# A change to a kernel

A Trainium2 kernel in raw Bass. Each change is traced through the code before it is run; then its result is given, and at the end why.

## The inputs

From the reference program:

~~~python
D_MODEL = 1024
BATCH = 1
SEQ = 256
DEPTH = 2
HEAD_DIM = 64
ROPE_THETA = 500000.0
ROT_DIM = HEAD_DIM // 4
GRID_W = 64
EPS = 1e-6
NEG_INF = -1e30
QBLK = 128
A_HEADS = 3 * D_MODEL // (4 * HEAD_DIM)
A_WIDTH = A_HEADS * HEAD_DIM
A_PATTERNS = ((128, 1), (512, 4), (2048, 16))
B_GROUP_DIM = 64
B_GROUPS = D_MODEL // (4 * B_GROUP_DIM)
B_WIDTH = B_GROUPS * B_GROUP_DIM
B_CHUNK = 128
EVEN_IN = 3 * A_WIDTH + 2 * B_WIDTH
C_HEADS = D_MODEL // (2 * HEAD_DIM)
C_Q_RANK = D_MODEL // 4
C_KV_RANK = D_MODEL // 8
C_NOPE = HEAD_DIM
C_ROPE = HEAD_DIM // 2
C_V = HEAD_DIM
D_HEADS = D_MODEL // (2 * HEAD_DIM)
D_KV_HEADS = 2
D_GROUP = D_HEADS // D_KV_HEADS
D_THETA = 10000.0
ODD_IN = C_Q_RANK + C_KV_RANK + C_ROPE + (D_HEADS + 2 * D_KV_HEADS) * HEAD_DIM
N_EXPERTS = 16
EC_FACTOR = 2
EXPERT_FF = 512
N_Q_HEADS = 8
N_KV_HEADS = 2
GROUP = N_Q_HEADS // N_KV_HEADS
WINDOW = 128
ATTN_BLOCK = WINDOW
Q_WIDTH = N_Q_HEADS * HEAD_DIM
KV_WIDTH = N_KV_HEADS * HEAD_DIM
def setup_inputs(seed=0):
    out = dict(first_inputs(seed))
    for name, value in second_inputs(seed + 1).items():
        if name != "x":
            out[name + "_2"] = value
    return out
def setup_inputs(seed=0):
    import zlib
    import numpy as np
    out = dict(_drawn_inputs(seed))
    spreads = {}
    factors = {'even_gmlp_norm': 2.966,
     'even_b_spatial': 2.881,
     'odd_cq_norm': 8.0,
     'odd_ckv_norm': 8.0,
     'odd_dq_norm': 8.0,
     'odd_dk_norm': 8.0,
     'norm_ffn1_2': 4.677,
     'norm_mix_2': 3.495,
     'norm_ffn2_2': 5.541,
     'attn_sinks_2': 18.126,
     'conv_ln_g_2': 22.343,
     'conv_ln_b_2': 23.126,
     'gate_a_b_2': 51.319,
     'gate_x_b_2': 33.801,
     'norm_final_2': 22.141,
     'conv_b_b_2': 8.0,
     'lru_conv_b_2': 4.944,
     'rel_bias_2': 3.226}
    for name, (base, spread) in spreads.items():
        noise = np.random.default_rng([zlib.crc32(name.encode()), seed]).standard_normal(out[name].shape)
        drawn = base * np.exp(spread * noise) if base else spread * noise
        out[name] = jnp.asarray(drawn.astype(out[name].dtype))
    for name, factor in factors.items():
        out[name] = (out[name] * factor).astype(out[name].dtype)
    return out
~~~

## The kernel

This version passes the check below. Parts that the changes do not touch are left out, as marked.

~~~python
from contextlib import ExitStack
import concourse.bass as bass
import numpy as np
from concourse import mybir
F32 = mybir.dt.float32
F32R = mybir.dt.float32r
BF16 = mybir.dt.bfloat16
ACT = mybir.ActivationFunctionType
ALU = mybir.AluOpType
AX = mybir.AxisListType
P = 128
T = 256
NT = T // P
# ... lines 14 to 17 left out
EPS, LN_EPS = 1e-6, 1e-5
# ... lines 19 to 26 left out
HD = 64
A_HEADS, C_HEADS, G_HEADS, S_HEADS = 12, 8, 8, 8
C_DIM = 96
KW = 31
LW = 4
STAGES = [("a_in", 6), ("a_out", 2), ("moe0", 3 * E), ("c_in", 3), ("c_up", 1), ("c_out", 2), ("moe1", 3 * E),
          ("ffn0", 17), ("s_in", 4), ("s_out", 2), ("ffn1", 17), ("ffn2", 17), ("r_in", 4), ("r_gate", 1),
          ("r_out", 2), ("ffn3", 17)]
START, N_SLOTS = {}, 0
# ... lines 36 to 38 left out
PARAMS = [("gains", 10 * KD), ("router", 2 * KD * E), ("gmlp", 256), ("wsT", 4 * P), ("bs", 4), ("cgain", 3),
# ... lines 40 to 51 left out
SPAN = 512
def build(nc, stream, params, consts, buckets, final_rows, x_in, out, debug):
    ctx = ExitStack()
    with ctx:
# ... lines 56 to 71 left out
        stat = sb("stat", [P, 256])
        ones = sb("ones", [E, T])
        bank = [ctx.enter_context(nc.psum_tensor(f"bank{i}", [P, 512], F32)) for i in range(8)]
        spread = nc.dram_tensor("spread", [8, SPAN], F32)
# ... lines 76 to 96 left out
        TMP = 14848 - 3072
# ... lines 98 to 108 left out
        power_in = sem("power_in")
        power_out = sem("power_out")
        xn_done = [sem("xn0_done"), sem("xn1_done")]
        turned = sem("turned")
        turn_out = [sem("turn_out_act"), sem("turn_out_dve")]
        turn_src = sem("turn_src")
# ... lines 115 to 178 left out
        def step(eng, ins):
            ins.then_inc(dve_step, 1)
            dve_steps[0] += 1
            eng.wait_ge(dve_step, dve_steps[0])
        NORMS = [0, 1, 2, 3, 5, 6, 7, 8, 9, 10]
        FINALS = [4, 11]
        def norm_groups(q):
            groups = []
            for b in range(4):
                pieces = [(xn[:, t, (2 * b + kk) * P:(2 * b + kk + 1) * P], kk * T + t * P, P, P)
                          for kk in range(2) for t in range(NT)]
                outs = [(hT[:, 2 * b + kk, :], (P, kk * T, T), gains[:, q, 2 * b + kk:2 * b + kk + 1])
                        for kk in range(2)]
                groups.append((pieces, outs))
            return groups
        def cat_groups():
            groups = []
            for b in range(4):
                pieces = [(cat[:, t, (2 * b + kk) * P:(2 * b + kk + 1) * P], kk * T + t * P, P, P)
                          for kk in range(2) for t in range(NT)]
                groups.append((pieces, [(hT[:, 2 * b:2 * b + 2, :].rearrange("p a b -> p (a b)"), (P, 0, 512), None)]))
            return groups
        def pair_groups(blocks):
            groups = []
            for i in range(0, len(blocks), 2):
                pieces, outs = [], []
                for kk, (src, rows, dst) in enumerate(blocks[i:i + 2]):
                    pieces += [(src(t), kk * T + t * P, rows, P) for t in range(NT)]
                    outs.append((dst, (rows, kk * T, T), None))
                groups.append((pieces, outs))
            return groups
        uA = region(0, (NT, FF))
        qkA = region(5632, (12, T))
        A_GROUPS = pair_groups([(lambda t, b=b: uA[:, t, b * P:(b + 1) * P], P, qkA[:, b, :]) for b in range(12)])
        uC = region(0, (NT, 1280))
        upq = region(2560, (NT, 768))
        upkv = region(4096, (NT, D))
        qcT = region(6144, (C_HEADS, T))
        kcT = region(8192, (C_HEADS, T))
        dT = region(10240, (6, T))
        cT = region(TMP, (3, T))
        xnf = xn[:, :, :].rearrange("p a b -> p (a b)")
        kc = xnf[:, 0:1536].rearrange("p (t h c) -> p t h c", t=NT, h=C_HEADS)
        dkk = xnf[:, 1536:2048].rearrange("p (t h c) -> p t h c", t=NT, h=4)
        cg = pc("cgain")
        C1_GROUPS = [
            ([(uC[:, t, k * P:(k + 1) * P], k * T + t * P, P, P) for k in range(2) for t in range(NT)],
             [(cT[:, k, :], (P, k * T, T), cg[:, k:k + 1]) for k in range(2)]),
            ([(uC[:, t, 256:384], t * P, P, P) for t in range(NT)], [(cT[:, 2, :], (P, 0, T), cg[:, 2:3])]),
# ... lines 228 to 235 stand in the diff
        glu = region(1536, (4, T + KW - 1))
        gluf = W[:, 1536:1536 + 4 * (T + KW - 1)]
        gate_s = region(2680, (2, T))
        qkS = region(3192, (6, T))
        bias_s = region(4728, (S_HEADS, 2 * T))
        rows_s = region(TMP - 1024, (S_HEADS, 2 * T))
        conv_s = [cat[:, c // 2, 512 + (c % 2) * T:512 + (c % 2 + 1) * T] for c in range(4)]
        onehot = W[0:32, 8824:8824 + SPAN]
        off_mask = W[0:8, 9336:9336 + SPAN]
        spread_sb = W[0:8, 9848:9848 + SPAN]
        S1_GROUPS = pair_groups([(lambda t, b=b: uS[:, t, b * P:(b + 1) * P], P, qkS[:, b, :]) for b in range(4)]
                                + [(lambda t, b=b: dkk[:, t, 2 * b:2 * b + 2, :].rearrange("p a b -> p (a b)"), P,
                                    qkS[:, 4 + b, :]) for b in range(2)])
        gate_r = region(0, (KD, T))
        pad_r = region(2048, (KD, T + LW - 1))
        pad_rf = W[:, 2048:2048 + KD * (T + LW - 1)]
        rec = region(4120, (KD, T))
        dec = region(6168, (KD, T))
        inp = region(8216, (KD, T))
        tnh = region(10264, (KD, T))
        spare = pad_rf[:, 0:2048].rearrange("p (a b) -> p a b", a=KD)
        hsel = region(0, (GRP, KD, P))
        pick = region(4096, (NT, 512))
        pickg = region(5120, (NT, 512))
        putT = region(6144, (GRP, T))
        hcur = region(7168, (KD, P))
        pcur = region(8192, (T,))
        ybuf = region(8448, (D,))
        silu_e = region(9472, (2, P))
        act_e = region(9728, (2, P))
        actT_e = region(9984, (2, P))
        aff = region(10240, (NT, E))
        scan_a = W[0:E, 10272:10272 + T]
        scan_b = W[0:E, 10528:10528 + T]
        chosen = W[0:E, 10784:10784 + T]
        placed = W[0:E, 11040:11040 + T]
        top8 = W[0:E, 11296:11304]
        posT = region(11304, (NT, E))
        silu_f = region(2048, (2, T))
# ... lines 275 to 281 stand in the diff
            TURN_AT[name] = (len(TURNS), len(TURNS) + len(groups))
            TURNS += groups
        SPLIT_TURNS = ("n0", "cat_a", "n2", "cat_c", "n4", "cat_s", "n6", "n7", "n9")
        TURN_DONE, totals = [], {}
        for name, (first, end) in TURN_AT.items():
            for g in range(first, end):
                signal = turn_lo if name in SPLIT_TURNS else turn_out[g % 2]
                totals[signal.name] = totals.get(signal.name, 0) + 1
                TURN_DONE.append((signal, totals[signal.name]))
        def turn_pe(pe, name, lo=0, hi=None):
            first, end = TURN_AT[name]
            for g in range(first + lo, end if hi is None else first + hi):
                if g >= 4:
                    pe.wait_ge(*TURN_DONE[g - 4])
                for src, at, rows, cols in TURNS[g][0]:
                    last = nc.tensor.transpose(bank[g % 4][0:rows, at:at + cols], src, ident)
                last.then_inc(turned, 1)
        def turn_evac(eng, which, name):
            for g in range(*TURN_AT[name]):
                if g % 2 != which:
                    continue
                eng.wait_ge(turned, g + 1)
                for dst, (rows, at, n), gain in TURNS[g][1]:
                    src = bank[g % 4][0:rows, at:at + n]
                    if which == 0:
                        last = nc.scalar.activation(dst, src, ACT.Copy, scale=1.0 if gain is None else gain)
                    elif gain is None:
                        last = nc.vector.tensor_copy(dst, src)
                    else:
                        last = nc.vector.tensor_scalar(dst, src, gain, None, ALU.mult)
                last.then_inc(turn_out[which], 1)
        def split_evac(eng, which, name, j):
# ... lines 314 to 319 left out
            for kk in range(2):
                k = 2 * j + kk
                src, high = bank[g % 4][:, kk * T:(kk + 1) * T], hT_hi[:, k, :]
                gain = None if name.startswith("cat") else gains[:, int(name[1:]), k:k + 1]
                if which == 0:
                    last = nc.scalar.activation(high, src, ACT.Copy, scale=1.0 if gain is None else gain)
                elif gain is None:
                    last = nc.vector.tensor_tensor(low[:, k, :], src, high.bitcast(F32), ALU.subtract)
                else:
                    last = nc.vector.scalar_tensor_tensor(low[:, k, :], src, gain, high.bitcast(F32), ALU.mult,
# ... lines 330 to 343 left out
        STAGE_UNITS = {"a_in": 24, "a_out": 8, "c_in": 12, "c_out": 8, "ffn0": UNITS, "s_out": 8, "ffn1": UNITS,
                       "ffn2": UNITS, "ffn3": UNITS}
# ... lines 346 to 376 left out
        PROJ, PROJ_AT = [], {}
        SPLIT_PROJ = {"a_in": "n0", "a_out": "cat_a", "c_in": "n2", "c_out": "cat_c", "s_out": "cat_s"}
        def plain(n, width, last=True):
# ... lines 380 to 387 left out
        n = START["a_in"]
        stage("a_in", [plain(n + c, 512 if c < 5 else 256) for c in range(6)])
        stage("a_out", [plain(START["a_out"] + c, 512) for c in range(2)])
        n = START["c_in"]
        stage("c_in", [plain(n, 512), plain(n + 1, 512), plain(n + 2, 256)])
        n = START["c_up"]
        stage("c_up", [up(n, 2, 0, 0, 768, 512, False), up(n, 2, 0, 512, 768, 256, False),
# ... lines 395 to 407 left out
        def late_up(m):
            return PROJ_AT["c_up"][0] + 2 <= m < PROJ_AT["c_up"][1]
# ... lines 410 to 476 left out
        def split_proj(eng, which, name, dst=None, midway=None):
            first, end = PROJ_AT[name]
            part_of = split_low if which else split_high
            for j in range(4):
# ... lines 481 to 483 left out
                if j >= EARLY or name not in STAGE_AFTER.values():
                    part_of(eng, name, j)
            for m in range(first, end):
# ... lines 487 to 489 left out
                if dst is not None:
                    proj_copy_one(eng, m, which, dst(m - first))
# ... lines 492 to 500 left out
        def proj_copy_one(eng, m, t, dst):
            proj_out(eng, m, t)
            src = proj_bank(m, t)[:, 0:PROJ[m][4]]
            if t == 0:
                nc.scalar.activation(dst, src, ACT.Copy).then_inc(proj_free[t], 1)
            else:
                nc.vector.tensor_copy(dst, src).then_inc(proj_free[t], 1)
        def proj_copy(eng, name, t, dst):
            first, end = PROJ_AT[name]
            for m in range(first, end):
                proj_copy_one(eng, m, t, dst(m - first))
        def projected(eng, name):
            m = PROJ_AT[name][1] - 1
            eng.wait_ge(proj_free[0], freed(m, 0))
            eng.wait_ge(proj_free[1], freed(m, 1))
        def residual_add(v, name):
            first, end = PROJ_AT[name]
            for m in range(first, end):
                for t in range(NT):
                    early = m == end - 1 and t == 0 and split_stage(m) is not None
                    if early:
                        v.wait_ge(tail_done, TAILS.index(name) + 1)
                    else:
                        proj_out(v, m, t)
                    xs = x[:, t, (m - first) * 512:(m - first + 1) * 512]
                    add = nc.vector.tensor_tensor(xs, proj_bank(m, t)[:, :], xs, ALU.add)
                    if early:
                        add.then_inc(x_half, 1)
                    else:
                        add.then_inc(x_ready if m == end - 1 and t == 1 else proj_free[t], 1)
        X_SOURCE = [(x_loaded, 16), (x_ready, 1), (scatter_added, 4), (x_ready, 2), (scatter_added, 8), (x_ready, 3),
                    (x_ready, 4), (x_ready, 5), (x_ready, 6), (x_ready, 7), (x_ready, 8), (x_ready, 9)]
# ... lines 533 to 541 stand in the diff
            squares = W[:, D:2 * D]
            nc.scalar.activation(squares, x[:, 0, :], ACT.Square, accum_out=stat[:, SS:SS + 1]).then_inc(sq_done, 1)
            if name in STAGE_AFTER:
                act.wait_ge(*X_SOURCE[p])
                for u in range(EARLY):
                    split_high(act, STAGE_AFTER[name], u)
            if name is not None:
                act.wait_ge(power_out, POWERS[name] + 1)
                nc.scalar.activation(xn[:, 0, :], x[:, 0, :], ACT.Copy, scale=stat[:, RS:RS + 1]).then_inc(xn_done[0], 1)
        def power_pool(pool, name, src, dst, w):
            pool.wait_ge(power_in, POWERS[name] + 1)
            nc.gpsimd.tensor_tensor(stat[:, dst:dst + w], stat[:, src:src + w], cc("half")[:, 0:w],
                                    ALU.pow).then_inc(power_out, 1)
        def norm_root(v, p, name):
            v.wait_ge(*X_SOURCE[p])
            nc.vector.tensor_tensor_reduce(xn[:, 1, :], x[:, 1, :], x[:, 1, :], 1.0, 0.0, ALU.mult, ALU.add,
                                           stat[:, SS + 1:SS + 2]).then_inc(sq_done, 1)
            v.wait_ge(sq_done, 2 * (p + 1))
            nc.vector.tensor_scalar(stat[:, MS:MS + 2], stat[:, SS:SS + 2], 1.0 / D, EPS, ALU.mult,
                                    ALU.add).then_inc(power_in, 1)
            v.wait_ge(power_out, POWERS[name] + 1)
        def norm_dve(v, p, q):
            norm_root(v, p, f"n{q}")
            nc.vector.tensor_scalar(xn[:, 1, :], x[:, 1, :], stat[:, RS + 1:RS + 2], None, ALU.mult).then_inc(xn_done[1], 1)
            if f"n{q}" in STAGE_AFTER:
                for u in range(EARLY):
                    split_low(v, STAGE_AFTER[f"n{q}"], u)
            else:
                turn_evac(v, 1, f"n{q}")
        def norm_pe(pe, q):
            pe.wait_ge(xn_done[0], q + 1)
            pe.wait_ge(xn_done[1], q + 1)
            turn_pe(pe, f"n{q}")
            if f"n{q}" not in SPLIT_TURNS:
                turns_out(pe, f"n{q}")
        def final_norm(v, p, i):
            norm_root(v, p, f"f{i}")
            v.wait_ge(final_in, 16 * (i + 1))
            for t in range(NT):
                last = nc.vector.scalar_tensor_tensor(x[:, t, :], x[:, t, :], stat[:, RS + t:RS + t + 1],
                                                      W[:, 0:D] if i else cat[:, 0, :], ALU.mult, ALU.mult)
            last.then_inc(x_ready, 1)
        def half_rows(h):
            return slice(64 * (h % 2), 64 * (h % 2) + 64)
        band = cc("band")
        HEADS = {
            "a": [(qkA[half_rows(h), h // 2, :], qkA[half_rows(h), 6 + h // 2, :],
                   lambda s, h=h: uA[:, s, 1536 + h * HD:1536 + (h + 1) * HD], HD ** -0.5, band, None, h * HD)
                  for h in range(A_HEADS)],
            "c": [(qcT[0:C_DIM, h, :], kcT[0:C_DIM, h, :], lambda s, h=h: upkv[:, s, h * P + HD:(h + 1) * P],
                   C_DIM ** -0.5, None, None, h * HD) for h in range(C_HEADS)]
                 + [(dT[half_rows(h), h // 2, :], dT[half_rows(h), 4 + h // 4, :],
                     lambda s, h=h: uC[:, s, 1152 + (h // 4) * HD:1152 + (h // 4 + 1) * HD],
                     HD ** -0.5, None, None, 512 + h * HD) for h in range(G_HEADS)],
            "s": [(qkS[half_rows(h), h // 2, :], qkS[half_rows(h), 4 + h // 4, :],
                   lambda s, h=h: uS[:, s, 640 + (h // 4) * HD:640 + (h // 4 + 1) * HD],
                   HD ** -0.5, bias_s[:, h, :], h, h * HD) for h in range(S_HEADS)],
        }
        HEAD_AT = {"a": 0, "c": A_HEADS, "s": A_HEADS + C_HEADS + G_HEADS}
        SINK_NEG = 128
        def attend_pe(pe, name):
            g0, heads = HEAD_AT[name], HEADS[name]
            for i in range(len(heads) + 3):
                if i < len(heads):
                    g, (q, k, *_) = g0 + i, heads[i]
# ... lines 607 to 611 left out
                if 2 <= i < len(heads) + 2:
# ... lines 613 to 621 left out
                if i >= 3:
                    g, v = g0 + i - 3, heads[i - 3][2]
                    pe.wait_ge(probsT_done, g + 1)
                    ge(pe, cat_done, g - 1)
                    for t in range(NT):
                        for s in range(NT):
                            mm = nc.tensor.matmul(bank[2 + g % 2][:, t * HD:(t + 1) * HD],
# ... lines 629 to 631 left out
        def attend_act(act, name):
            g0, heads = HEAD_AT[name], HEADS[name]
            for i in range(len(heads) + 2):
                if i < len(heads):
# ... lines 636 to 641 left out
                    if heads[i][5] is not None:
# ... lines 643 to 649 left out
        def attend_dve(v, name, between=None):
            g0, heads = HEAD_AT[name], HEADS[name]
            for i in range(len(heads) + 3):
                if i < len(heads):
                    scale, bias, sink = heads[i][3:6]
# ... lines 655 to 660 left out
                    else:
                        step(v, nc.vector.scalar_tensor_tensor(probs[:, g % 3, :], bank[4 + g % 2][:, :], scale,
                                                               bias, ALU.mult, ALU.add))
                    top = nc.vector.tensor_reduce(stat[:, at:at + 2],
                                                  probs[:, g % 3, :].rearrange("p (t s) -> p t s", t=NT), AX.X,
                                                  ALU.max, negate=True)
                    if sink is not None:
# ... lines 668 to 670 left out
                        top = nc.vector.tensor_scalar(stat[:, at + 4:at + 6], stat[:, at:at + 2],
                                                      pc("sinks")[:, sink:sink + 1], None, ALU.add)
                    top.then_inc(masked_done, 1)
                if i >= 3:
# ... lines 675 to 677 left out
                    if heads[i - 3][5] is not None:
                        step(v, nc.vector.tensor_tensor(sums, sums, stat[:, at + 6:at + 8], ALU.add))
                    step(v, nc.vector.reciprocal(stat[:, at + 8:at + 10], sums))
                    v.wait_ge(heads_done, g + 1)
                    col = heads[i - 3][6]
                    nc.vector.tensor_tensor(cat[:, :, col:col + HD],
                                            bank[2 + g % 2][:, 0:NT * HD].rearrange("p (t c) -> p t c", t=NT),
                                            stat[:, at + 8:at + 10].unsqueeze(2).to_broadcast([P, NT, HD]),
# ... lines 686 to 688 left out
        def rope(v, items, half, signal=None, at=TMP):
            temps = []
            for view, cos, sin in items:
# ... lines 692 to 695 left out
                nc.vector.tensor_tensor(a, view, cos.unsqueeze(1).to_broadcast([P, h, r]), ALU.mult)
                for lo in range(0, r, 2 * half):
                    mid, hi = lo + half, lo + 2 * half
                    nc.vector.tensor_tensor(b[:, :, lo:mid], view[:, :, mid:hi],
                                            sin[:, lo:mid].unsqueeze(1).to_broadcast([P, h, half]), ALU.mult)
                    last = nc.vector.tensor_tensor(b[:, :, mid:hi], view[:, :, lo:mid],
                                                   sin[:, mid:hi].unsqueeze(1).to_broadcast([P, h, half]), ALU.mult)
            step(v, last)
            for (view, _, _), (a, b) in zip(items, temps):
                last = nc.vector.tensor_tensor(view, a, b, ALU.add)
# ... lines 706 to 712 left out
        def a_mix_dve(v):
            split_proj(v, 1, "a_in", lambda c: uA[:, 1, c * 512:c * 512 + PROJ[PROJ_AT["a_in"][0] + c][4]])
            projected(v, "a_in")
            v.wait_ge(params_in, 16)
            for t in range(NT):
                rope(v, [(uA[:, t, 0:1536].rearrange("p (h c) -> p h c", c=HD)[:, :, 0:16], ropeA[:, 0, t, :],
                          ropeA[:, 1, t, :])], 8, turn_src if t else None)
            v.wait_ge(gelu_done, 1)
            v.wait_ge(turn_src, 1)
            sq = region(TMP, (NT, 256))
            step(v, nc.vector.tensor_tensor(sq, gate_v, gate_v, ALU.mult))
            step(v, nc.vector.tensor_reduce(stat[:, 80:88].rearrange("p (t g) -> p t g", t=NT),
                                            sq.rearrange("p t (g c) -> p t g c", g=4), AX.X, ALU.add))
            nc.vector.tensor_scalar(stat[:, 80:88], stat[:, 80:88], 1.0 / HD, EPS, ALU.mult,
                                    ALU.add).then_inc(power_in, 1)
            v.wait_ge(power_out, POWERS["gmlp"] + 1)
            for t in range(NT):
                gv = gate_v[:, t, :].rearrange("p (g c) -> p g c", g=4)
                last = nc.vector.tensor_tensor(gv, gv, stat[:, 104 + 4 * t:108 + 4 * t].unsqueeze(2)
                                               .to_broadcast([P, 4, HD]), ALU.mult)
            step(v, last)
            nc.vector.tensor_tensor(gate_v, gate_v, pc("gmlp").unsqueeze(1).to_broadcast([P, NT, 256]),
                                    ALU.mult).then_inc(gating_in, 1)
            turn_evac(v, 1, "a")
            v.wait_ge(gating_done, 1)
            for g in range(4):
                mixed = bank[0][:, :].rearrange("p (t c) -> p t c", t=NT)[:, :, g * HD:(g + 1) * HD]
                last = nc.vector.scalar_tensor_tensor(cat[:, :, 768 + g * HD:768 + (g + 1) * HD], mixed,
                                                      pc("bs")[:, g:g + 1], gate_u[:, :, g * HD:(g + 1) * HD],
                                                      ALU.add, ALU.mult)
            last.then_inc(turn_src, 1)
# ... lines 744 to 746 left out
        def a_mix_act(act):
            split_proj(act, 0, "a_in", lambda c: uA[:, 0, c * 512:c * 512 + PROJ[PROJ_AT["a_in"][0] + c][4]])
            projected(act, "a_in")
            act.wait_ge(params_in, 16)
            nc.scalar.activation(uA[:, :, 2304:2816], uA[:, :, 2304:2816], ACT.Gelu_apprx_tanh).then_inc(gelu_done, 1)
            turn_evac(act, 0, "a")
            attend_act(act, "a")
            split_proj(act, 0, "a_out")
        def a_mix_pe(pe):
            split_proj_pe(pe, "a_in")
            pe.wait_ge(params_in, 16)
            pe.wait_ge(turn_src, 1)
            turn_pe(pe, "a")
            turns_out(pe, "a")
            pe.wait_ge(gating_in, 1)
            wsT = pc("wsT").rearrange("p (g q) -> p g q", g=4)
            for t in range(NT):
                for g in range(4):
                    mm = nc.tensor.matmul(bank[0][:, t * 256 + g * HD:t * 256 + (g + 1) * HD], wsT[:, g, :],
                                          gate_v[:, t, g * HD:(g + 1) * HD], start=True, stop=True)
            mm.then_inc(gating_done, 1)
            attend_pe(pe, "a")
            pe.wait_ge(turn_src, 2)
            pe.wait_ge(cat_done, HEAD_AT["a"] + A_HEADS)
            turn_pe(pe, "cat_a")
            split_proj_pe(pe, "a_out")
        ropeC = cc("ropeC").rearrange("p (n t c) -> p n t c", n=2, t=NT)
        ropeD = cc("ropeD").rearrange("p (n t c) -> p n t c", n=2, t=NT)
        def c_mix_dve(v):
# ... lines 776 to 801 stand in the diff
                                               .to_broadcast([P, 10, HD]), ALU.mult)
            step(v, last)
            step(v, nc.vector.tensor_tensor(uC[:, :, 512:1152], uC[:, :, 512:1152],
                                            pc("dgain").unsqueeze(1).to_broadcast([P, NT, 640]), ALU.mult))
# ... lines 806 to 811 stand in the diff
            projected(v, "c_up")
            for t in range(NT):
                rope(v, [(upq[:, t, :].rearrange("p (h c) -> p h c", c=C_DIM)[:, :, HD:C_DIM], ropeC[:, 0, t, :],
                          ropeC[:, 1, t, :]),
# ... lines 816 to 826 stand in the diff
            residual_add(v, "c_out")
        def c_mix_act(act):
            split_proj(act, 0, "c_in", lambda c: uC[:, 0, c * 512:c * 512 + PROJ[PROJ_AT["c_in"][0] + c][4]])
# ... lines 830 to 835 stand in the diff
        def c_mix_pe(pe):
            split_proj_pe(pe, "c_in")
            pe.wait_ge(turn_src, 3)
# ... lines 839 to 845 stand in the diff
            pe.wait_ge(cat_done, HEAD_AT["c"] + C_HEADS + G_HEADS)
            turn_pe(pe, "cat_c")
            split_proj_pe(pe, "c_out")
        router = pc("router").rearrange("p (l k e) -> p l k e", l=2, k=KD)
        iota = cc("iota")
        def moe_pe(pe, l, n0):
            q = 1 if l == 0 else 3
            s, a, d = 15 * l, 7 * l, 11 * l
            for t in range(NT):
                for k in range(KD):
                    mm = nc.tensor.matmul(bank[4][:, t * E:(t + 1) * E], hT[:, k, t * P:(t + 1) * P],
                                          router[:, l, k, :], start=(k == 0), stop=(k == KD - 1))
            mm.then_inc(route_pe, 1)
            pe.wait_ge(route_dve, d + 2)
            for t in range(NT):
                mm = nc.tensor.transpose(bank[5][0:E, t * P:(t + 1) * P], aff[:, t, :], ident)
            mm.then_inc(route_pe, 1)
            pe.wait_ge(route_dve, d + 3)
# ... lines 864 to 892 left out
            def group(g, first):
                seen = 4 * l + g
                for e in range(GRP):
                    na, nb, nd = n0 + 3 * e, n0 + 3 * e + 1, n0 + 3 * e + 2
# ... lines 897 to 943 left out
        def moe_act(act, l, n0):
# ... lines 945 to 964 left out
            def group(g, first):
                seen = 4 * l + g
                for e in range(GRP):
                    nd = n0 + 3 * e + 2
# ... lines 969 to 982 left out
        def moe_dve(v, l, n0):
# ... lines 984 to 986 left out
            nc.vector.tensor_reduce(stat[:, 72:74], bank[4][:, 0:NT * E].rearrange("p (t e) -> p t e", t=NT), AX.X,
# ... lines 988 to 990 left out
            nc.vector.tensor_tensor(aff, aff, stat[:, 76:78].unsqueeze(2).to_broadcast([P, NT, E]),
# ... lines 992 to 994 left out
            src, dst = scan_a, scan_b
            for _ in range(CAP // 8):
                step(v, nc.vector.max(top8, src))
                step(v, nc.vector.match_replace(dst, top8, src, -1.0))
                src, dst = dst, src
            step(v, nc.vector.tensor_scalar(chosen, src, -1.0, None, ALU.is_equal))
            step(v, nc.vector.tensor_tensor_scan(dst, ones[:, :], chosen, 0.0, ALU.mult, ALU.add))
            step(v, nc.vector.tensor_tensor(placed, dst, chosen, ALU.mult))
            nc.vector.tensor_scalar(placed, placed, -1.0, None, ALU.add).then_inc(route_dve, 1)
            v.wait_ge(route_pe, s + 3)
            step(v, nc.vector.tensor_copy(posT.rearrange("p t e -> p (t e)"), bank[4][:, 0:NT * E]))
            for t in range(NT):
                last = nc.vector.tensor_tensor(pick[:, t, :].rearrange("p (e c) -> p e c", e=E),
                                               iota.unsqueeze(1).to_broadcast([P, E, CAP]),
                                               posT[:, t, :].unsqueeze(2).to_broadcast([P, E, CAP]), ALU.is_equal)
# ... lines 1010 to 1016 left out
            for t in range(NT):
                last = nc.vector.tensor_tensor(pickg[:, t, :].rearrange("p (e c) -> p e c", e=E),
                                               pick[:, t, :].rearrange("p (e c) -> p e c", e=E),
                                               aff[:, t, :].unsqueeze(2).to_broadcast([P, E, CAP]), ALU.mult)
# ... lines 1021 to 1030 left out
            def group(g, first):
                seen = 4 * l + g
                for e in range(GRP):
                    nd = n0 + 3 * e + 2
# ... lines 1035 to 1049 left out
                for t in range(NT):
                    for half in range(2):
                        xs = x[:, t, half * 512:(half + 1) * 512]
                        last = nc.vector.tensor_tensor(xs, bank[2 * t + half][:, :], xs, ALU.add)
# ... lines 1054 to 1064 left out
        FFN_TURNS = {"ffn0": "n4", "ffn1": "n6", "ffn2": "n7", "ffn3": "n9"}
# ... lines 1066 to 1147 left out
        def ffn_dve(v, i):
# ... lines 1149 to 1172 left out
            for t in range(NT):
# ... lines 1174 to 1177 left out
                for half in range(2):
                    xs = x[:, t, half * 512:(half + 1) * 512]
                    last = nc.vector.scalar_tensor_tensor(xs, bank[2 * t + half][:, :], 0.5, xs, ALU.mult, ALU.add)
# ... lines 1181 to 1183 left out
        def s_mix_pe(pe):
            n0 = START["s_in"]
            pe.wait_ge(bucket_in, 32)
            nc.tensor.matmul(bank[0][0:8, :], pc("relb")[0:32, :], onehot, start=True, stop=True).then_inc(spread_done, 1)
            places = [(n0, 0, P), (n0, 2 * P, 3 * P), (n0 + 1, 0, P), (n0 + 1, 2 * P, 3 * P)]
            for c, (n, av, ag) in enumerate(places):
                if c % 2 == 0:
                    loaded(pe, n)
                w = slot(n).rearrange("p (k c) -> p k c", k=KD)
                for at, col in ((0, av), (T, ag)):
                    for k in range(KD):
                        mm = nc.tensor.matmul(bank[4 + c][:, at:at + T], w[:, k, col:col + P], hT[:, k, :],
                                              start=(k == 0), stop=(k == KD - 1))
                if c % 2 == 0:
                    mm.then_inc(wide_done, 1)
                else:
                    release(mm, n)
            pe.wait_ge(spread_ready, 1)
            proj_pe(pe, "s_in")
            pe.wait_ge(rows_in, 32)
            pe.wait_ge(wide_act, 4)
            pe.wait_ge(wide_dve, 4)
            for h in range(S_HEADS):
# ... lines 1207 to 1213 stand in the diff
            attend_pe(pe, "s")
            pe.wait_ge(conv_done, 1)
            for t in range(NT):
                for c in range(4):
                    mm = nc.tensor.transpose(conv_bank[t][:, c * P:(c + 1) * P], conv_s[c][:, t * P:(t + 1) * P], ident)
            mm.then_inc(conv_turned, 1)
            pe.wait_ge(cat_done, HEAD_AT["s"] + S_HEADS)
            turn_pe(pe, "cat_s", 0, 2)
            pe.wait_ge(conv_cat, 1)
            turn_pe(pe, "cat_s", 2, 4)
            split_proj_pe(pe, "s_out")
        def s_mix_act(act):
            n0 = START["s_in"]
            act.wait_ge(spread_ready, 1)
            act.dma_start(spread.ap(), spread_sb).then_inc(spread_out, 16)
            act.wait_ge(spread_out, 16)
            for t in range(NT):
                src = bass.AP(tensor=spread, offset=P - P * t, ap=[[1, P], [SPAN, S_HEADS], [1, T]])
                act.dma_start(rows_s[:, :, t * T:(t + 1) * T], src).then_inc(rows_in, 16)
            for c in range(4):
                if c % 2 == 0:
                    act.wait_ge(wide_done, 1 + c // 2)
                else:
                    used(act, n0 + c // 2)
# ... lines 1238 to 1243 left out
            turn_evac(act, 0, "s1")
# ... lines 1245 to 1249 left out
        def s_mix_dve(v):
# ... lines 1251 to 1255 left out
            nc.vector.tensor_tensor(spread_sb, bank[0][0:8, :], off_mask, ALU.add).then_inc(spread_ready, 1)
# ... lines 1257 to 1261 left out
            def taps(first, end):
                for i in range(first, end):
                    j, c = TAPS[i]
                    g = glu[:, c, j:j + T]
                    if j == 0:
                        v.wait_ge(wide_dve, c + 1)
                        tap = nc.vector.tensor_scalar(conv_s[c], g, convw[:, c, 0:1], pc("convb")[:, c:c + 1],
                                                      ALU.mult, ALU.add)
                    else:
                        v.wait_ge(tap_done, i - 1)
                        tap = nc.vector.scalar_tensor_tensor(conv_s[c], g, convw[:, c, j:j + 1], conv_s[c],
                                                             ALU.mult, ALU.add)
# ... lines 1274 to 1281 left out
            projected(v, "s_in")
            for t in range(NT):
                for b in range(4):
                    last = nc.vector.tensor_copy(dkk[:, t, b, :], uS[:, t, 512 + (b // 2) * HD:576 + (b // 2) * HD])
            last.then_inc(turn_src, 1)
            taps(84, 104)
            turn_evac(v, 1, "s1")
# ... lines 1289 to 1296 left out
            nc.vector.tensor_scalar(stat[:, 80:84], stat[:, 148:152], LN_EPS, None, ALU.add).then_inc(power_in, 1)
            v.wait_ge(power_out, POWERS["ln"] + 1)
# ... lines 1299 to 1303 left out
            step(v, nc.vector.tensor_tensor(ct, ct, pc("lng").unsqueeze(1).to_broadcast([P, NT, 512]), ALU.mult))
            nc.vector.tensor_tensor(ct, ct, pc("lnb").unsqueeze(1).to_broadcast([P, NT, 512]), ALU.add)\
# ... lines 1306 to 1311 left out
        def r_mix_pe(pe):
            n0 = START["r_in"]
            def halves(g):
                n = n0 + g // 2
# ... lines 1316 to 1349 left out
        def r_mix_act(act):
            n0 = START["r_in"]
# ... lines 1352 to 1383 left out
        def r_mix_dve(v):
            n0 = START["r_in"]
            v.wait_ge(x_ready, 7)
            e, u, ln, d, z = stat[:, 176:184], stat[:, 184:192], stat[:, 192:200], stat[:, 200:208], stat[:, 208:216]
# ... lines 1388 to 1390 left out
            nc.vector.tensor_scalar(u, e, 1.0, None, ALU.add).then_inc(rec_dve, 1)
# ... lines 1392 to 1394 left out
            step(v, nc.vector.tensor_tensor(d, d, z, ALU.add))
# ... lines 1396 to 1398 left out
            step(v, nc.vector.tensor_tensor(d, d, ln, ALU.mult))
            step(v, nc.vector.tensor_tensor(z, z, e, ALU.mult))
            step(v, nc.vector.tensor_tensor(d, d, z, ALU.add))
# ... lines 1402 to 1406 left out
            for g in range(4):
                if g % 2:
                    used(v, n0 + g // 2)
# ... lines 1410 to 1414 left out
                for i in range(2 * LW):
                    j, k = i // 2, 2 * g + i % 2
                    src = pad_r[:, k, j:j + T]
                    if j == 0:
                        tap = nc.vector.tensor_scalar(rec[:, k, :], src, rconvw[:, k, 0:1],
                                                      pc("rconvb")[:, k:k + 1], ALU.mult, ALU.add)
                    else:
                        v.wait_ge(tap_done, base + 2 * (LW - 1) * g + i - 1)
                        tap = nc.vector.scalar_tensor_tensor(rec[:, k, :], src, rconvw[:, k, j:j + 1], rec[:, k, :],
                                                             ALU.mult, ALU.add)
# ... lines 1425 to 1434 left out
            nc.vector.scalar_tensor_tensor(tnh, spare, 1.0, tnh, ALU.add, ALU.mult).then_inc(rec_dve, 1)
            v.wait_ge(rec_act, 14)
            step(v, nc.vector.tensor_tensor(tnh, tnh, inp, ALU.mult))
            for k in range(KD):
                last = nc.vector.tensor_tensor_scan(rec[:, k, :], dec[:, k, :], tnh[:, k, :], 0.0, ALU.mult, ALU.add)
# ... lines 1440 to 1467 left out
        def _(act):
# ... lines 1469 to 1473 left out
            def norm(p, q):
                save(p)
                norm_act(act, p, f"n{q}")
                if f"n{q}" not in SPLIT_TURNS:
                    turn_evac(act, 0, f"n{q}")
# ... lines 1479 to 1520 left out
            norm_dve(v, 2, 2)
            c_mix_dve(v)
            norm_dve(v, 3, 3)
            moe_dve(v, 1, START["moe1"])
            final_norm(v, 4, 0)
            norm_dve(v, 5, 4)
            ffn_dve(v, 0)
            norm_dve(v, 6, 5)
            s_mix_dve(v)
            norm_dve(v, 7, 6)
            ffn_dve(v, 1)
            norm_dve(v, 8, 7)
            ffn_dve(v, 2)
            norm_dve(v, 9, 8)
            r_mix_dve(v)
            norm_dve(v, 10, 9)
            ffn_dve(v, 3)
            final_norm(v, 11, 1)
        @block.gpsimd
# ... lines 1540 to 1546 stand in the diff
                if name == "n3":
                    moe_pool(pool, 1)
        @block.tensor
        def _(pe):
            pe.wait_ge(const_in, 32)
            norm_pe(pe, 0)
            a_mix_pe(pe)
            norm_pe(pe, 1)
            moe_pe(pe, 0, START["moe0"])
            norm_pe(pe, 2)
            c_mix_pe(pe)
            norm_pe(pe, 3)
            moe_pe(pe, 1, START["moe1"])
            norm_pe(pe, 4)
            ffn_pe(pe, 0)
            norm_pe(pe, 5)
            s_mix_pe(pe)
            norm_pe(pe, 6)
# ... lines 1565 to 1608 left out
def param_columns(i):
# ... lines 1610 to 1613 left out
    parts = {
        "gains": np.concatenate([by_tile(g) for g in gains], 1),
        "router": i["moe_w_router"].reshape(2, KD, P, E).transpose(2, 0, 1, 3),
        "gmlp": rows(i["even_gmlp_norm"][0]),
# ... lines 1618 to 1627 left out
def weight_stream(i):
# ... lines 1629 to 1653 left out
    wide("a_in", i["even_w_in"][0])
    wide("a_out", i["even_w_out"][0])
    experts("moe0", 0)
    w, n = i["odd_w_in"][0], START["c_in"]
# ... lines 1658 to 1660 left out
    n = START["c_up"]
# ... lines 1662 to 1665 left out
    ffn("ffn0", i["ffn1_wg_2"][0], i["ffn1_wu_2"][0], i["ffn1_wd_2"][0])
# ... lines 1667 to 1673 left out
    ffn("ffn1", i["ffn2_wg_2"][0], i["ffn2_wu_2"][0], i["ffn2_wd_2"][0])
    ffn("ffn2", i["ffn1_wg_2"][1], i["ffn1_wu_2"][1], i["ffn1_wd_2"][1])
# ... lines 1676 to 1680 left out
    ffn("ffn3", i["ffn2_wg_2"][1], i["ffn2_wu_2"][1], i["ffn2_wd_2"][1])
# ... lines 1682 to 1702 left out
~~~

## The check

Each version is built for the chip and then run in the instruction-level simulator with its race detector on. The run must end, and the outputs must be finite and agree with the reference within bounds. A version can fail by a data race, a semaphore race, a deadlock, NaN or inf, wrong values, a read of memory that it has not written, or a refusal by the build. The simulator fills memory that was never written with NaN and refuses most reads of bytes that still belong to an earlier tile.

## Change 1, to the kernel above

~~~diff
--- before.py
+++ after.py
@@ -228,8 +228,9 @@
         ]
         C2_GROUPS = pair_groups(
             [(lambda t, h=h: upq[:, t, h * C_DIM:(h + 1) * C_DIM], C_DIM, qcT[0:C_DIM, h, :]) for h in range(C_HEADS)]
-            + [(lambda t, h=h: kc[:, t, h, :], C_DIM, kcT[0:C_DIM, h, :]) for h in range(C_HEADS)]
-            + [(lambda t, b=b: uC[:, t, 512 + b * P:640 + b * P], P, dT[:, b, :]) for b in range(4)]
+            + [(lambda t, h=h: kc[:, t, h, :], C_DIM, kcT[0:C_DIM, h, :]) for h in range(C_HEADS)])
+        C3_GROUPS = pair_groups(
+            [(lambda t, b=b: uC[:, t, 512 + b * P:640 + b * P], P, dT[:, b, :]) for b in range(4)]
             + [(lambda t, b=b: dkk[:, t, 2 * b:2 * b + 2, :].rearrange("p a b -> p (a b)"), P, dT[:, 4 + b, :])
                for b in range(2)])
         uS = region(0, (NT, 768))
@@ -275,7 +276,7 @@
         act_f = region(2560, (2, T))
         TURNS, TURN_AT = [], {}
         for name, groups in (("n0", norm_groups(0)), ("a", A_GROUPS), ("cat_a", cat_groups()), ("n1", norm_groups(1)),
-                             ("n2", norm_groups(2)), ("c1", C1_GROUPS), ("c2", C2_GROUPS), ("cat_c", cat_groups()),
+                             ("n2", norm_groups(2)), ("c1", C1_GROUPS), ("c3", C3_GROUPS), ("c2", C2_GROUPS), ("cat_c", cat_groups()),
                              ("n3", norm_groups(3)), ("n4", norm_groups(4)), ("n5", norm_groups(5)),
                              ("s1", S1_GROUPS), ("cat_s", cat_groups()), ("n6", norm_groups(6)),
                              ("n7", norm_groups(7)), ("n8", norm_groups(8)), ("n9", norm_groups(9))):
@@ -533,9 +534,9 @@
         TAILS = ["a_out", "c_out", "ffn0", "s_out", "ffn1", "ffn2", "ffn3"]
         X_HALF = {1: 1, 3: 2, 6: 3, 7: 4, 8: 5, 9: 6, 11: 7}
         POWERS = {name: i for i, name in enumerate(
-            ["n0", "gmlp", "n1", "n2", "heads", "n3", "f0", "n4", "n5", "ln", "n6", "n7", "n8", "n9", "f1"])}
+            ["n0", "gmlp", "n1", "n2", "latents", "heads", "n3", "f0", "n4", "n5", "ln", "n6", "n7", "n8", "n9", "f1"])}
         SS, MS, RS = 64, 66, 68
-        STAGE_AFTER = {"n0": "a_in", "n2": "c_in", "n4": "ffn0", "n6": "ffn1", "n7": "ffn2", "n9": "ffn3"}
+        STAGE_AFTER = {"n2": "c_in", "n4": "ffn0", "n6": "ffn1", "n7": "ffn2", "n9": "ffn3"}
         EARLY = 2
         def norm_act(act, p, name=None):
             act.wait_ge(*((x_half, X_HALF[p]) if p in X_HALF else X_SOURCE[p]))
@@ -776,26 +777,28 @@
             split_proj(v, 1, "c_in", lambda c: uC[:, 1, c * 512:c * 512 + PROJ[PROJ_AT["c_in"][0] + c][4]])
             projected(v, "c_in")
             sq = W[:, 6144:6144 + 2304].rearrange("p (t c) -> p t c", t=NT)
-            for t in range(NT):
-                last = nc.vector.tensor_tensor(sq[:, t, :], uC[:, t, 0:1152], uC[:, t, 0:1152], ALU.mult)
-            step(v, last)
+            step(v, nc.vector.tensor_tensor(sq[:, :, 0:384], uC[:, :, 0:384], uC[:, :, 0:384], ALU.mult))
             nc.vector.tensor_reduce(stat[:, 80:82], sq[:, :, 0:256], AX.X, ALU.add)
-            nc.vector.tensor_reduce(stat[:, 82:84], sq[:, :, 256:384], AX.X, ALU.add)
-            for t in range(NT):
-                last = nc.vector.tensor_reduce(stat[:, 84 + 10 * t:94 + 10 * t],
-                                               sq[:, t, 512:1152].rearrange("p (h c) -> p h c", c=HD), AX.X, ALU.add)
-            step(v, last)
+            step(v, nc.vector.tensor_reduce(stat[:, 82:84], sq[:, :, 256:384], AX.X, ALU.add))
             nc.vector.tensor_scalar(stat[:, 80:82], stat[:, 80:82], 1.0 / 256, EPS, ALU.mult, ALU.add)
-            nc.vector.tensor_scalar(stat[:, 82:84], stat[:, 82:84], 1.0 / 128, EPS, ALU.mult, ALU.add)
-            nc.vector.tensor_scalar(stat[:, 84:104], stat[:, 84:104], 1.0 / HD, EPS, ALU.mult,
+            nc.vector.tensor_scalar(stat[:, 82:84], stat[:, 82:84], 1.0 / 128, EPS, ALU.mult,
                                     ALU.add).then_inc(power_in, 1)
-            v.wait_ge(power_out, POWERS["heads"] + 1)
+            last = nc.vector.tensor_tensor(sq[:, :, 512:1152], uC[:, :, 512:1152], uC[:, :, 512:1152], ALU.mult)
+            v.wait_ge(power_out, POWERS["latents"] + 1)
             for t in range(NT):
                 nc.vector.tensor_scalar(uC[:, t, 0:256], uC[:, t, 0:256], stat[:, 104 + t:105 + t], None, ALU.mult)
                 last = nc.vector.tensor_scalar(uC[:, t, 256:384], uC[:, t, 256:384], stat[:, 106 + t:107 + t], None,
                                                ALU.mult)
             last.then_inc(turn_src, 1)
+            v.wait_ge(turn_src, 3)
+            for t in range(NT):
+                last = nc.vector.tensor_reduce(stat[:, 84 + 10 * t:94 + 10 * t],
+                                               sq[:, t, 512:1152].rearrange("p (h c) -> p h c", c=HD), AX.X, ALU.add)
+            step(v, last)
+            nc.vector.tensor_scalar(stat[:, 84:104], stat[:, 84:104], 1.0 / HD, EPS, ALU.mult,
+                                    ALU.add).then_inc(power_in, 1)
             turn_evac(v, 1, "c1")
+            v.wait_ge(power_out, POWERS["heads"] + 1)
             for t in range(NT):
                 dv = uC[:, t, 512:1152].rearrange("p (h c) -> p h c", c=HD)
                 last = nc.vector.tensor_tensor(dv, dv, stat[:, 108 + 10 * t:118 + 10 * t].unsqueeze(2)
@@ -806,6 +809,9 @@
             for t in range(NT):
                 rope(v, [(uC[:, t, 512:1152].rearrange("p (h c) -> p h c", c=HD), ropeD[:, 0, t, :],
                           ropeD[:, 1, t, :])], 16, at=6144)
+                for b in range(4):
+                    last = nc.vector.tensor_copy(dkk[:, t, b, :], uC[:, t, 1024 + (b // 2) * HD:1088 + (b // 2) * HD])
+            last.then_inc(turn_src, 1)
             turns_out(v, "c1")
             proj_copy(v, "c_up", 1, lambda c: (upq[:, 1, 0:512], upq[:, 1, 512:768], upkv[:, 1, 0:512],
                                                upkv[:, 1, 512:1024])[c])
@@ -816,11 +822,10 @@
                          (uC[:, t, 384:416].unsqueeze(1), ropeC[:, 0, t, :], ropeC[:, 1, t, :])], 16)
             for t in range(NT):
                 nc.vector.tensor_copy(kc[:, t, :, 0:HD], upkv[:, t, :].rearrange("p (h c) -> p h c", h=8)[:, :, 0:HD])
-                nc.vector.tensor_copy(kc[:, t, :, HD:C_DIM],
-                                      uC[:, t, 384:416].unsqueeze(1).to_broadcast([P, C_HEADS, C_DIM - HD]))
-                for b in range(4):
-                    last = nc.vector.tensor_copy(dkk[:, t, b, :], uC[:, t, 1024 + (b // 2) * HD:1088 + (b // 2) * HD])
+                last = nc.vector.tensor_copy(kc[:, t, :, HD:C_DIM],
+                                             uC[:, t, 384:416].unsqueeze(1).to_broadcast([P, C_HEADS, C_DIM - HD]))
             last.then_inc(turn_src, 1)
+            turn_evac(v, 1, "c3")
             turn_evac(v, 1, "c2")
             attend_dve(v, "c")
             split_proj(v, 1, "c_out")
@@ -830,6 +835,7 @@
             turn_evac(act, 0, "c1")
             proj_copy(act, "c_up", 0, lambda c: (upq[:, 0, 0:512], upq[:, 0, 512:768], upkv[:, 0, 0:512],
                                                  upkv[:, 0, 512:1024])[c])
+            turn_evac(act, 0, "c3")
             turn_evac(act, 0, "c2")
             attend_act(act, "c")
             split_proj(act, 0, "c_out")
@@ -839,7 +845,10 @@
             turn_pe(pe, "c1")
             turns_out(pe, "c1")
             proj_pe(pe, "c_up")
+            projected(pe, "c_up")
             pe.wait_ge(turn_src, 4)
+            turn_pe(pe, "c3")
+            pe.wait_ge(turn_src, 5)
             turn_pe(pe, "c2")
             turns_out(pe, "c2")
             attend_pe(pe, "c")
@@ -1207,7 +1216,7 @@
                 ge(pe, bias_out, h - 3)
                 nc.tensor.matmul(bank[4 + h % 4][:, :], flip, rows_s[:, h, :], start=True,
                                  stop=True).then_inc(bias_done, 1)
-            pe.wait_ge(turn_src, 5)
+            pe.wait_ge(turn_src, 6)
             turn_pe(pe, "s1")
             turns_out(pe, "s1")
             pe.wait_ge(bias_out, S_HEADS)
@@ -1540,7 +1549,7 @@
         def _(pool):
             pool.wait_ge(const_in, 32)
             for name in POWERS:
-                src, dst, w = {"gmlp": (80, 104, 8), "heads": (80, 104, 24), "ln": (80, 104, 4)}.get(name, (MS, RS, 2))
+                src, dst, w = {"gmlp": (80, 104, 8), "latents": (80, 104, 4), "heads": (84, 108, 20), "ln": (80, 104, 4)}.get(name, (MS, RS, 2))
                 power_pool(pool, name, src, dst, w)
                 if name == "n1":
                     moe_pool(pool, 0)
~~~

### Trace

1. The hunks, in order.
 - C2_GROUPS keeps the qcT and kcT blocks. The four uC blocks and two dkk blocks, both going to dT, become C3_GROUPS.
 - The TURNS list gains "c3" between "c1" and "c2".
 - POWERS gains "latents" before "heads".
 - STAGE_AFTER loses `"n0": "a_in"`.
 - c_mix_dve splits the squares into columns 0:384 and 512:1152, with two power requests, a wait on turn_src 3, and the head statistics after it.
 - The dkk copies move behind the D rope with a new turn_src increment. The later increment stays, and DVE gains a c3 evacuation.
 - ACT gains a c3 evacuation.
 - PE gains `projected`, turn_pe "c3" and a wait for 5.
 - s_mix_pe waits for 6 instead of 5.
 - The pool maps "latents" to (80, 104, 4) and "heads" to (84, 108, 20).

2. Groups. C2 before had 8+8+4+2 = 22 blocks, so 11 groups. Now c2 has 16 blocks and 8 groups, and c3 has 6 blocks and 3 groups. The kk pairs inside c3 are (uC0,uC1), (uC2,uC3), (dkk0,dkk1), as before. c1 has 2 groups. Issue order on PE is c1, c3, c2, the list order, and both evacuators use the same order. Group numbers follow the list, so `turned` counts agree. This closes.

3. Powers. The pool walks POWERS in order: n0, gmlp, n1, n2, latents, heads, n3. Does each request have its increment? DVE increments power_in once for latents (the fifth) and once for heads (the sixth), and waits power_out 5 and 6. n3 becomes index 6, asked for seventh. All later indices move through the dictionary. The hook on "n3" goes by name. Latents takes 80:84 to 104:108; heads takes 84:104 to 108:128, and the readers use 104+t, 106+t and 108+10t. The counts agree.

4. Statistics. Is the reduce over sq columns 512:1152 ordered after its product? The product is followed by the scalings whose last member increments turn_src, and `v.wait_ge(turn_src, 3)` follows. The a stage gives 1 at rope t=1 and 2 at the gating, so this is 3. The product is earlier on the same in-order DVE queue, and `step` rests on the same last-one increment. The latents' reduces end in a `step` before their in-place scalings; the Trainium skill warns that program order alone does not make a DVE read-after-write safe, and here the wait stands between them. Closed.

5. turn_src elsewhere. The new increment after the dkk copies is 4, the kc one is 5, and the s stage's dkk one is 6. PE waits 3, 4, 5, 6. All increments come from DVE in order, so each wait is met by one history. Closed.

6. dkk moved early. It occupies xnf columns 1536:2048. Its previous readers are the n2 transposes of xn, which finished before the c_in projections. The copies read uC[1024:1152] after the rope, whose ending lies in left-out lines. dT at 10240 to 11776 stops where TMP begins, at 14848 − 3072 = 11776, and cT lies from TMP on. PE's `projected(pe, "c_up")` precedes the c3 transposes. Nothing fails here.

7. The remaining hunk is `STAGE_AFTER` without "n0". Who reads this name? `split_proj` tests `name not in STAGE_AFTER.values()`; with "a_in" gone it splits all j from 0 to 3 itself, so those units are still covered. `norm_act` skips its early `split_high`. Both are consistent.

8. `norm_dve` also branches on it: `if f"n{q}" in STAGE_AFTER:` early `split_low`, `else: turn_evac(v, 1, f"n{q}")`. Before, every norm in SPLIT_TURNS (n0, n2, n4, n6, n7, n9) was a key of STAGE_AFTER, so the else arm ran only for n1, n3, n5 and n8. Now n0 is in SPLIT_TURNS but not in STAGE_AFTER. Does the DVE therefore run `turn_evac(v, 1, "n0")`? The call for the first norm is in left-out lines, but the pattern `norm_dve(v, 2, 2)` and the printed `norm_pe(pe, 0)` point to `norm_dve(v, 0, 0)`. So it runs.

9. What it does: TURN_AT["n0"] is (0, 4). DVE takes g = 1 and g = 3, waits `turned` 2 and 4, reads bank 1 and bank 3, writes hT[:, 2:4] and hT[:, 6:8] with the gain, and increments turn_out[1] twice. PE issues groups 0 to 3 with no bank wait, so this does not hang.

10. ACT is not told. Its `norm` skips turn_evac for split turns, and its `split_proj(act, 0, "a_in", ...)` evacuates the same banks through split_evac, reading bank[g % 4] into hT_hi. That wait is in left-out lines, but no printed wait orders it against DVE's new reads of banks 1 and 3. The Trainium skill, on PSUM, has two engines on the same bank and quadrant collide, reads against reads included. Whether hT_hi is the storage of hT stands in an unseen line; if it is, the writes clash too.

11. The counts go wrong independently of that. TURN_DONE is built with `signal = turn_lo if name in SPLIT_TURNS else turn_out[g % 2]`, so n0 adds nothing to the expected turn_out totals. "a" has 6 groups, g = 4 to 9. Group 5 is turn_out[1] at 1, group 7 at 2, group 9 at 3. But turn_out[1] already stands at 2 after n0. When PE reaches g = 9, `pe.wait_ge(*TURN_DONE[5])` asks turn_out[1] >= 1, which is met by n0's increments. PE then transposes into bank[9 % 4] = bank 1 while DVE may still be reading bank 1 for group 5. PE's wait at g = 8, on turn_out[0], concerns ACT only. The write is unordered with the read.

12. The rest inherits the offset: `turns_out(pe, "a")`, in left-out lines but presumably on the same signals, would let attend_pe read qkA before DVE's last two groups land. Every later turn_out[1] wait is two increments early. No wait becomes unreachable, so no deadlock arises from it.

13. Weighing. The c stage's rearrangement holds in the printed lines. The removed "n0" key sends DVE into a second evacuation of n0, giving unordered PSUM accesses with ACT and early bank reuse by PE. A race detector meets this at the very first norm or at the first "a" turns, before any wrong value is compared. The forecast is a data race, with wrong values the next likeliest.

Verdict before the run: it fails with a data race (chance of passing: 5 in 100).

### Result

The version failed with a data race.

~~~text
PsumBankConflict: PSUM bank conflict (core 0): Activation READ(bank1) and the earlier DVE READ(bank1) both use PSUM bank 1, partitions 0-31, and nothing orders them: the earlier instruction is DVE instruction #7 and engine Activation is only synchronized with DVE instructions through #5.
Prior Instruction I-1845 : DVE TensorScalarPtr out=[dt.float32@hT_set+768:[[2048, 128], [1, 256]]] in=[dt.float32@bank1_set+256:[[512, 128], [1, 256]], dt.float32@par_set+3:[[2983, 128], [1, 1]]] op0=AluOpType.mult reverse0=False op1=AluOpType.bypass reverse1=False apply_transpose=False is_tensor_scalar_addr=False is_scalar_tensor_tensor=False is_tensor_tensor_scan=False negate_second_output=False  update:S[turn_out_dve]++1
Current Instruction I-150 : ACT Activation wait:S[turned]>=2 out=[dt.float32r@hT_hi_49_set+512:[[2048, 128], [1, 256]]] in=[dt.float32@bank1_set:[[512, 128], [1, 256]], 0, dt.float32@par_set+2:[[2983, 128], [1, 1]], 0] func=ActivationFunctionType.Copy 
~~~

## Trying a fix

Steps 8 and 10 found it: the earlier DVE instruction #7 is `turn_evac`'s k=3 half of group 1 (bank1+256, gain par+3, hT+768), and the unordered Activation read is k=2 into hT_hi. Restoring `"n0": "a_in"` sends DVE back to `split_low` and leaves the c rearrangement intact.

~~~diff
--- before.py
+++ after.py
@@ -537,5 +537,5 @@
             ["n0", "gmlp", "n1", "n2", "latents", "heads", "n3", "f0", "n4", "n5", "ln", "n6", "n7", "n8", "n9", "f1"])}
         SS, MS, RS = 64, 66, 68
-        STAGE_AFTER = {"n2": "c_in", "n4": "ffn0", "n6": "ffn1", "n7": "ffn2", "n9": "ffn3"}
+        STAGE_AFTER = {"n0": "a_in", "n2": "c_in", "n4": "ffn0", "n6": "ffn1", "n7": "ffn2", "n9": "ffn3"}
         EARLY = 2
         def norm_act(act, p, name=None):
~~~

With the key back, `norm_dve` skips `turn_evac` for n0 and `turn_out[1]` again starts at zero for stage a, as in the passing kernel. The remaining risk is a fault in the c stage that this early stop hid. There c3 adds 3 groups and c2 keeps 8, so the total stays 11; the turn_src waits 3 to 6 and the power indices agree. Left-out lines, such as the proj banks, keep some doubt. Chance of passing: 90 in 100.

The patched version passed the check.

The run confirms that with `"n0": "a_in"` back no fault shows; the c stage's rearrangement passed along with it, and the patched version was not run on a chip. The patch cures the fault: the second evacuation of n0 is gone. It gives up the removal of n0's early splits. Another place to mend is `norm_dve`, which still branches on `STAGE_AFTER` where ACT and PE test `SPLIT_TURNS`.

## Why change 1 failed

The rule that decides the case is in the message and in the Trainium skill's PSUM page: two engines on one bank and quadrant need an order between them, reads included. On the chip such an overlap raises a collision, the run completes with status 1004, and the colliding reads mostly return wrong data; this version was not run on one.

Before the change each norm in `SPLIT_TURNS` was also a key of `STAGE_AFTER`, so both tables gave DVE the same answer.

A chip run that overlaps these reads would be harmed (not run).

The trace in hindsight. The forecast was right. Steps 8 to 10 decided it. Step 10 left open whether `hT_hi` shares storage with hT; the reported clash is the bank read alone. Step 8's guess at the unprinted call for n0 is confirmed by I-1845, which also carries the first of the two surplus `turn_out[1]` increments. What steps 11 and 12 draw from those increments, at the "a" turns and later, was not reached by the run. Steps 6, 10 and 12 rested partly on left-out lines; the patched version's pass agrees with step 6's reading of the c stage.

To carry over. When a key is removed from a table that several engines' code consults, find every branch on that table, and check that each engine still makes the same choice as the others, which may test a different table such as `SPLIT_TURNS`.
